# A change to a kernel

A Trainium2 kernel in raw Bass. Each change is traced through the code before it is run; then its result is given, and at the end why.

## The inputs

From the reference program:

~~~python
D_MODEL = 1024
BATCH = 1
SEQ = 1024
DEPTH = 1
CHUNK = 64
PLE_DIM = 256
EPS = 1e-6
LRU_WIDTH = D_MODEL // 2
LRU_BLOCKS = 8
LRU_BLOCK = LRU_WIDTH // LRU_BLOCKS
CONV_WIDTH = 4
LRU_C = 8.0
N_Q_HEADS = 8
N_KV_HEADS = 2
HEAD_DIM = 64
Q_GROUP = N_Q_HEADS // N_KV_HEADS
WINDOW = 128
WINDOW_CHUNKS = WINDOW // CHUNK
ATTN_WIDTH = N_Q_HEADS * HEAD_DIM
KV_WIDTH = N_KV_HEADS * HEAD_DIM
MIX_WIDTH = LRU_WIDTH + ATTN_WIDTH
IN_WIDTH = 2 * LRU_WIDTH + ATTN_WIDTH + 2 * KV_WIDTH
D_FF = 4 * D_MODEL
NEG_INF = -1e30
kernel_name = "hymba_rglru_swa_sink_alibi_block"
_drawn_inputs = setup_inputs
def setup_inputs(seed: int = 0) -> dict:
    key = jax.random.key(seed)
    ks = jax.random.split(key, 24)
    f32 = jnp.float32
    def nrm(k, shape, scale):
        return jax.random.normal(k, shape, f32) * scale
    def gain(k, shape):
        return 1.0 + 0.05 * jax.random.normal(k, shape, f32)
    a0 = jax.random.uniform(ks[10], (DEPTH, LRU_WIDTH), f32, 0.9, 0.999)
    base = a0 ** (1.0 / LRU_C)
    lam = jnp.log(base) - jnp.log1p(-base)
    return {
        "x": nrm(ks[0], (BATCH, SEQ, D_MODEL), 1.0),
        "p": nrm(ks[1], (DEPTH, BATCH, SEQ, PLE_DIM), 1.0),
        "g_mix": gain(ks[2], (DEPTH, D_MODEL)),
        "w_in": nrm(ks[3], (DEPTH, D_MODEL, IN_WIDTH), D_MODEL ** -0.5),
        "w_conv": nrm(ks[4], (DEPTH, CONV_WIDTH, LRU_WIDTH), CONV_WIDTH ** -0.5),
        "b_conv": nrm(ks[5], (DEPTH, LRU_WIDTH), 0.02),
        "w_lru_a": nrm(ks[6], (DEPTH, LRU_BLOCKS, LRU_BLOCK, LRU_BLOCK), LRU_BLOCK ** -0.5),
        "b_lru_a": nrm(ks[7], (DEPTH, LRU_WIDTH), 0.02),
        "w_lru_i": nrm(ks[8], (DEPTH, LRU_BLOCKS, LRU_BLOCK, LRU_BLOCK), LRU_BLOCK ** -0.5),
        "b_lru_i": nrm(ks[9], (DEPTH, LRU_WIDTH), 0.02),
        "lru_lambda": lam,
        "sinks": nrm(ks[11], (DEPTH, N_Q_HEADS), 0.5),
        "g_lru_out": gain(ks[12], (DEPTH, LRU_WIDTH)),
        "g_attn_out": gain(ks[13], (DEPTH, ATTN_WIDTH)),
        "w_out": nrm(ks[14], (DEPTH, MIX_WIDTH, D_MODEL), MIX_WIDTH ** -0.5),
        "g_ffn": gain(ks[15], (DEPTH, D_MODEL)),
        "w_ff1": nrm(ks[16], (DEPTH, D_MODEL, D_FF), D_MODEL ** -0.5),
        "w_ff2": nrm(ks[17], (DEPTH, D_FF, D_MODEL), D_FF ** -0.5),
        "g_ple": gain(ks[18], (DEPTH, D_MODEL)),
        "w_ple_gate": nrm(ks[19], (DEPTH, D_MODEL, D_MODEL), D_MODEL ** -0.5),
        "w_ple_proj": nrm(ks[20], (DEPTH, PLE_DIM, D_MODEL), PLE_DIM ** -0.5),
        "g_final": gain(ks[21], (D_MODEL,)),
    }
def setup_inputs(seed=0):
    import zlib
    import numpy as np
    out = dict(_drawn_inputs(seed))
    spreads = {}
    factors = {'b_lru_a': 21.369, 'b_lru_i': 8.0, 'g_ple': 25.929}
    for name, (base, spread) in spreads.items():
        noise = np.random.default_rng([zlib.crc32(name.encode()), seed]).standard_normal(out[name].shape)
        drawn = base * np.exp(spread * noise) if base else spread * noise
        out[name] = __import__('jax').numpy.asarray(drawn.astype(out[name].dtype))
    for name, factor in factors.items():
        out[name] = (out[name] * factor).astype(out[name].dtype)
    return out
~~~

## The kernel

This version passes the check below. Parts that the changes do not touch are left out, as marked.

~~~python
from contextlib import ExitStack
import numpy as np
import concourse.bass as bass
from concourse import mybir
F32 = mybir.dt.float32
F32R = mybir.dt.float32r
ALU = mybir.AluOpType
ACT = mybir.ActivationFunctionType
AX = mybir.AxisListType
P = 128
SEQ = 1024
D = 1024
KD = D // P
HALF = SEQ // 2
LRU = D // 2
LT = LRU // P
ATT = D // 2
HD = 64
# ... lines 19 to 22 left out
FF = 4 * D
# ... lines 24 to 27 left out
PAD = CHUNK
# ... lines 29 to 36 left out
GATE_PIECES = D // 256
PARTS = ((0, HALF), (HALF, HALF // 2), (HALF + HALF // 2, HALF // 2))
LAST = len(PARTS) - 1
# ... lines 40 to 50 left out
FIRST_FF = (1, 2, 0, 3)
GATE_AT = [7, 10, 13, 16]
H_MIX, H_LRU, H_ATT, H_PLE = 0, 16, 24, 32
SS_MIX, SS_LRU, SS_ATT, SS_FFN, SS_PLE, SS_FIN = 0, 2, 4, 6, 8, 10
SQ_TILES = [8, 8, 4, 4, 4, 4, 8, 8, 8, 8] + [12, 4, 4]
SQ_BY = [sum(SQ_TILES[:n + 1]) for n in range(len(SQ_TILES))]
RING = 2
GATE_TOKENS = (PARTS[0], (HALF, HALF), PARTS[1], PARTS[2])
CELLS = [(m, t) for t in (0, 1) for m in range(4)] + [(m, 0) for m in range(4, KD)] + [
    (m, t) for t in (2, 3) for m in range(4, KD)]
LATE_CELLS = [c for c in CELLS if c[1] > 0]
# ... lines 62 to 67 stand in the diff
WARM, WARM_END = 9, 7
VEC = {}
for _name, _n in (("g_mix", KD), ("w_conv", 4 * LT), ("b_conv", LT), ("b_lru_a", LT), ("b_lru_i", LT),
                  ("lru_lambda", LT), ("g_lru_out", LT), ("g_attn_out", LT), ("g_ffn", KD), ("g_ple", KD),
                  ("g_final", KD), ("sinks", 8)):
    VEC[_name] = slice(sum(v.stop - v.start for v in VEC.values()), sum(v.stop - v.start for v in VEC.values()) + _n)
NVEC = sum(v.stop - v.start for v in VEC.values())
def build(nc, x, p, vectors, gates_w, w_in, w_out, w_ff1, w_ff2, w_ple_gate, w_ple_proj, alibi, out):
    ctx = ExitStack()
    with ctx:
        KB = 1024
# ... lines 79 to 81 left out
        def sem(name):
            return ctx.enter_context(nc.semaphore(name))
        XT, HH, HL, WH, WL, ST = 0, 32 * KB, 64 * KB, 96 * KB, 112 * KB, 128 * KB
        T, Y, G, Q = 144 * KB, 160 * KB, 176 * KB, 192 * KB
        KV = 208 * KB
        xT = at("xT", XT, [P, KD, SEQ])
# ... lines 88 to 108 left out
        bias = at("bias", G + 12 * KB, [P, 512])
# ... lines 110 to 134 left out
        r_fin = at("r_fin", KV, [P, SEQ])
        sq2 = at("sq2", Q + 4 * KB, [P, RING, HALF])
        acc2 = at("acc2", KV + 4 * (PAD + SEQ), [P, SEQ])
# ... lines 138 to 143 left out
        for name, shape in (("r_mix", [P, SEQ]), ("ident", [P, P]), ("ones", [P, P]), ("vec", [P, NVEC]),
                            ("nsink", [P, 8]), ("eps", [P, 1]),
                            ("lam", [P, 6, LT]), ("nmax", [P, 2, 8]), ("smax", [P, 2, 8]),
# ... lines 147 to 151 left out
        r_mix, ident, ones, vec = (small[n] for n in ("r_mix", "ident", "ones", "vec"))
        relu = at("relu", KV + 2 * 4 * (PAD + SEQ), [P, 2, HALF])
        ones_r = at("ones_r", at_byte, [P, P], F32R)
        nsink, eps, lam = (small[n] for n in ("nsink", "eps", "lam"))
# ... lines 156 to 158 left out
        c_tanh, c_exp = lam[:, 4, :], lam[:, 5, :]
        bank = [ctx.enter_context(nc.psum_tensor(f"bank{i}", [P, HALF], F32)) for i in range(8)]
        x_in = [sem(f"x_in{i}") for i in range(8)]
        stage_in = [sem(f"stage_in{i}") for i in range(STAGES)]
        vec_in, gatew_in, bias_in, p_in = sem("vec_in"), sem("gatew_in"), sem("bias_in"), sem("p_in")
        pw_in, pw_high, pw_ready, pp_kept = sem("pw_in"), sem("pw_high"), sem("pw_ready"), sem("pp_kept")
        last_square = sem("last_square")
        first_w_in, first_x_in, last_done = sem("first_w_in"), sem("first_x_in"), sem("last_done")
        first_high, first_low = sem("first_high"), sem("first_low")
        out_ready = [sem(f"out_ready{k}") for k in range(KD)]
        out_done = [sem(f"out_done{pair}") for pair in range(KD // 2)]
        ones_ready, total_high, total_low = sem("ones_ready"), sem("total_high"), sem("total_low")
        consts, w_split, sq_used, p_ready, pool_chain = (
            sem(n) for n in ("consts", "w_split", "sq_used", "p_ready", "pool_chain"))
        main_done, gates_done, ss_done, vt_done, s_done, pt_done, o_done, ff1_done, ff2_done, gate_done, ple_done = (
            sem(n) for n in ("main_done", "gates_done", "ss_done", "vt_done", "s_done", "pt_done", "o_done",
                             "ff1_done", "ff2_done", "gate_done", "ple_done"))
        w_high, h_high, sq_done, rms_done, lam_exp, gates_sig, lru_tanh, lru_exp, lru_root = (
            sem(n) for n in ("w_high", "h_high", "sq_done", "rms_done", "lam_exp", "gates_sig", "lru_tanh",
                             "lru_exp", "lru_root"))
        gelu_done, vt_read, exp_done, pt0_read, u_high, pp_high, gate_sig, x_scaled = (
            sem(n) for n in ("gelu_done", "vt_read", "exp_done", "pt0_read", "u_high", "pp_high", "gate_sig",
                             "x_scaled"))
        dve_chain, lam_abs, lam_ready, h_ready, main_free, conv_done, lru_m2, state_done = (
            sem(n) for n in ("dve_chain", "lam_abs", "lam_ready", "h_ready", "main_free", "conv_done", "lru_m2",
                             "state_done"))
        y_done, y_normed, s_read, max_done, den_done, pt1_read, o_read, pads_ready = (
            sem(n) for n in ("y_done", "y_normed", "s_read", "max_done", "den_done", "pt1_read", "o_read",
                             "pads_ready"))
        att_normed, ffn_scaled, ffn_high, ffn_ready = (
            sem(n) for n in ("att_normed", "ffn_scaled", "ffn_high", "ffn_ready"))
        w1_in, w1_high, w1_split, s_made, w2_in, w2_high, w2_split, prod_done = (
            sem(n) for n in ("w1_in", "w1_high", "w1_split", "s_made", "w2_in", "w2_high", "w2_split", "prod_done"))
        p1_read, p5_read, u2_made, u3_made, c22_made, c12_made, c11_read, c21_made = (
            sem(n) for n in ("p1_read", "p5_read", "u2_made", "u3_made", "c22_made", "c12_made", "c11_read",
# ... lines 194 to 199 stand in the diff
        def half(hf):
            return slice(hf * HALF, (hf + 1) * HALF)
        def w1_quarter(ring, q):
            return ring[:, FF_FIRST % 2, :].rearrange("p (k m c) -> p k m c", k=KD, m=2)[
                :, LT * (q // 2):LT * (q // 2 + 1), q % 2, :]
        def left(i, w, c):
            return (w1_quarter(w, 0), c[:, 1], c[:, 0], w1_quarter(w, 1), c[:, 2], w1_quarter(w, 2),
                    w1_quarter(w, 3))[i]
        def right(i, h, t):
            return (h[:, 0:LT, half(1)], t[2], t[1], t[3], h[:, LT:KD, half(0)], h[:, LT:KD, half(1)], t[4])[i]
        def total_parts(n):
            tok = span(n)[0]
            if n < SS_PLE:
                return acc[:, tok], (att_total_hi if n < SS_FFN else ffn_total_hi)[:, tok], total_lo[:, tok]
            return acc2[:, tok], ple_total_hi[:, tok], total2_lo[:, tok]
        def total_rest(eng, n):
            src, hi, lo = total_parts(n)
            eng.wait_ge(total_high, SPLIT_SUMS.index(n) + 1)
            eng.tensor_tensor(lo, src, hi, ALU.subtract).then_inc(total_low, 1)
        def unit_tile(u):
            return ring_tile(sq, SQ_BY[SS_ATT - 1] + u)
# ... lines 221 to 265 left out
                eng.wait_ge(main_done, A0 + 12 + 4 * (n - IN_PIECES - 2))
        def tokens(part):
            return slice(PARTS[part][0], sum(PARTS[part]))
        def span(n):
            return (half(n % 2), HALF) if n < SS_FIN else (tokens(n - SS_FIN), PARTS[n - SS_FIN][1])
        def ring_tile(ring, q):
            return ring[:, q % RING, :] if q < SQ_BY[SS_FIN] else ring[:, q % RING, 0:PARTS[LAST][1]]
        def result(k, part):
            return xT[:, k, tokens(part)]
        def cell(q):
            m, t = CELLS[q]
# ... lines 277 to 286 stand in the diff
            q = SQ_BY[n] - SQ_TILES[n] + i
            if n >= 2 and i == 0:
                eng.wait_ge(ss_done, n - 1)
            eng.wait_ge(sq_done, q + 1)
            if q >= 1:
                eng.wait_ge(sq_used, q)
            dst, src = total[:, span(n)[0]], ring_tile(ring, q)
            if i == 0:
                eng.tensor_copy(dst, src).then_inc(sq_used, 1)
            else:
                eng.tensor_tensor(dst, dst, src, ALU.add).then_inc(sq_used, 1)
        block = ctx.enter_context(nc.Block())
        @block.sync
        def _(sp):
            def load_x(i):
                hf, k = i // 4, 2 * (i % 4)
                sp.dma_start(xT[:, k:k + 2, half(hf)], x.rearrange("(k p) t -> p k t", p=P)[:, k:k + 2, half(hf)]
                             ).then_inc(x_in[i], 16)
            def load_half(s, src):
                if s >= STAGES:
                    sp.wait_ge(w_split, s - STAGES + 1)
                sp.dma_start(stage[:, s % STAGES, :], src).then_inc(stage_in[s % STAGES], 16)
# ... lines 309 to 313 left out
            sp.dma_start(xT[:, 1, half(0)], x[P:2 * P, half(0)]).then_inc(x_in[0], 16)
# ... lines 315 to 326 left out
            sp.dma_start(bias[:, :], alibi).then_inc(bias_in, 16)
# ... lines 328 to 356 left out
            for part in range(LAST):
                for pair in range(KD // 2):
# ... lines 359 to 361 left out
                    sp.dma_start(out_tiles[:, k:k + 2, tokens(part)], result(slice(k, k + 2), part)
                                 ).then_inc(out_done[pair], 16)
            for run in SP_STORES:
                for k in range(run.start, run.stop):
                    sp.wait_ge(out_ready[k], LAST + 1)
                sp.dma_start(out_tiles[:, run, tokens(LAST)], result(run, LAST)).then_inc(last_done, 16)
            for pair in range(KD // 2):
                sp.wait_ge(out_done[pair], 16 * LAST)
            sp.wait_ge(last_done, 16 * (len(SP_STORES) + len(ACT_STORES)))
        @block.gpsimd
        def _(pool):
            pool.memset(ident[:, :], 0.0).then_inc(pool_chain, 1)
            pool.memset(ones[:, :], 1.0).then_inc(consts, 1)
            pool.memset(eps[:, :], EPS).then_inc(consts, 1)
            pool.wait_ge(pool_chain, 1)
            pool.affine_select(out=ident[:, :], in_=ident[:, :], compare_op=ALU.not_equal, fill=1.0,
# ... lines 378 to 387 left out
            def probs(u):
                pool.wait_ge(den_done, u + 1)
                e = prob[:, u % 2, :].rearrange("p (b k) -> p b k", k=P)
                pool.tensor_tensor(e, e, den[:, u % 2, :].unsqueeze(2).to_broadcast([P, 8, P]),
                                   ALU.mult).then_inc(p_ready, 1)
# ... lines 393 to 444 left out
            sums(SS_PLE, sq2, acc2)
# ... lines 446 to 450 left out
            sums(SS_PLE + 1, sq2, acc2)
            total_rest(pool, SS_PLE + 1)
            def final_add(q):
                m, t, tok, _ = cell(q)
                if m == 0:
                    pool.wait_ge(ss_done, SS_PLE + t + 1)
                pool.wait_ge(sq_done, SQ_BY[SS_FIN - 1] + q + 1)
                pool.wait_ge(sq_used, SQ_BY[SS_FIN - 1] + q)
                dst = acc2[:, tok]
                if m == 0:
                    pool.tensor_copy(dst, cell_square(q)).then_inc(sq_used, 1)
                else:
                    pool.tensor_tensor(dst, dst, cell_square(q), ALU.add).then_inc(sq_used, 1)
# ... lines 464 to 470 stand in the diff
        @block.tensor
        def _(pe):
            def passes(o, whi, wlo, hh, hl, first, last, onto=False):
                pe.matmul(o, whi, hh, start=first, stop=False, skip_group_check=onto)
                pe.matmul(o, whi, hl, start=False, stop=False, skip_group_check=onto)
                return pe.matmul(o, wlo, hh, start=False, stop=last, skip_group_check=onto)
            def group(g, n, kt, m, hf, k_h, h_first, ready, middle=None):
                cols = PIECE // kt
                o, before = main_bank(g)
                o = o[:, :]
                if before is not None:
                    pe.wait_ge(main_free, before + 1)
                for k in range(kt):
# ... lines 484 to 494 left out
                    last = passes(o, sl[0], sl[1], hh, hl, k == 0, k == kt - 1)
                last.then_inc(main_done, 1)
            def first_half():
# ... lines 498 to 510 left out
                for s in range(4):
# ... lines 512 to 514 left out
                    for k in range(4 * h + (s == 0), 4 * h + 4):
# ... lines 516 to 519 left out
                        for m in range(2):
                            c = k * 256 + m * P
                            last = passes(bank[2 * n + m][:, :], w_hi[:, n, c:c + P], w_lo[:, n, c:c + P],
                                          h_hi[:, k, half(0)], h_lo[:, k, half(0)], k == 0, k == KD - 1)
                            if k == KD - 1:
                                last.then_inc(main_done, 1)
                    if s == 2:
                        sum_rows(SS_MIX, acc, 7)
            def sum_rows(n, total, b):
                if n >= 1:
                    pe.wait_ge(rms_done, n)
                tok, width = span(n)
                if n in SPLIT_SUMS:
# ... lines 533 to 535 left out
                    pe.matmul(bank[b][:, 0:width], ones_r[:, :], hi, start=True, stop=False)
                    pe.matmul(bank[b][:, 0:width], ones_r[:, :], lo, start=False, stop=True).then_inc(ss_done, 1)
                else:
                    pe.wait_ge(sq_used, SQ_BY[n])
                    pe.matmul(bank[b][:, 0:width], ones[:, :], total[:, tok], start=True, stop=True
                              ).then_inc(ss_done, 1)
            def gates(j):
                pe.wait_ge(gatew_in, 16)
                pe.wait_ge(conv_done, j + 1)
                for hf in range(2):
# ... lines 546 to 550 left out
                    for i in range(2):
                        for n in range(2):
                            block = gate_block(0, n)
                            last = pe.matmul(bank[4 + 2 * hf + i][gate_block(i, n), :], gate_w[block, i, j, block],
                                             yl(j)[block, half(hf)], start=True, stop=True)
                        last.then_inc(gates_done, 1)
            def turn_v(i):
# ... lines 558 to 563 left out
                for c in range(4 * i, 4 * i + 4):
                    last = pe.transpose(bank[6 + i % 2][:, (c % 4) * P:(c % 4 + 1) * P],
                                        vT[:, c * CHUNK:c * CHUNK + P], ident[:, :])
                last.then_inc(vt_done, 1)
            def scores(u):
# ... lines 569 to 571 left out
                else:
                    pe.wait_ge(rms_done, SS_LRU + 2)
                for cp in range(2):
                    c = 2 * u + cp
                    for a in range(2):
                        for g in range(NKV):
                            r = slice(g * HD, (g + 1) * HD)
                            last = pe.matmul(bank[4 + g][:, (2 * cp + a) * P:(2 * cp + a + 1) * P],
                                             qT[r, c, 2 * a:2 * a + 2, :].rearrange("p a q -> p (a q)"),
                                             kT[r, c * CHUNK:c * CHUNK + P], start=True, stop=True)
                            if cp == 1 and a == 1:
                                last.then_inc(s_done, 1)
            def turn_p(u):
                pe.wait_ge(p_ready, u + 1)
                for g in range(NKV):
# ... lines 587 to 590 left out
                    for i in range(4):
                        last = pe.transpose(bank[6 + g][:, i * P:(i + 1) * P],
                                            prob[:, u % 2, (4 * g + i) * P:(4 * g + i + 1) * P], ident[:, :])
                    last.then_inc(pt_done, 1)
            def values(u):
# ... lines 596 to 601 left out
                for cp in range(2):
                    v, c = v_win(2 * u + cp)
                    for g in range(NKV):
                        last = pe.matmul(bank[3][g * HD:(g + 1) * HD, cp * 256:(cp + 1) * 256],
# ... lines 606 to 608 left out
                last.then_inc(o_done, 1)
            pe.wait_ge(consts, 1)
            for _ in range(WARM):
                pe.matmul(bank[7][:, 0:P], ones[:, :], ones[:, :], start=True, stop=True)
            pe.wait_ge(consts, 3)
            first_half()
            for g in range(4, IN_GROUPS):
# ... lines 616 to 619 left out
                if g == 7:
                    pe.wait_ge(rms_done, SS_MIX + 2)
# ... lines 622 to 655 left out
            def product(b, i):
# ... lines 657 to 666 left out
                for k in range(LT):
                    last = passes(o, whi[:, k, :], wlo[:, k, :], hh[:, k, :], hl[:, k, :], i < 4 and k == 0, k == LT - 1,
                                  i >= 4)
                last.then_inc(prod_done, 1)
            def ff2(b):
                for hf in range(2):
                    pe.wait_ge(u_ready, 4 * b + (2 * hf + 2 + RING_FREE))
                    for m in range(KD):
# ... lines 675 to 677 left out
                        for k in range(2):
                            c = k * D + m * P
                            hh, hl = u_hi[:, k, half(hf)], u_lo[:, k, half(hf)]
                            last = passes(o, w_hi[:, n2, c:c + P], w_lo[:, n2, c:c + P], hh, hl, k == 0, k == 1)
                        last.then_inc(ff2_done, 1)
            pe.sem_inc(relu_done, 4)
            pe.sem_inc(y_added, 4)
            pe.wait_ge(rms_done, SS_ATT + 2)
            pe.wait_ge(w_split, 2 * (FF_FIRST + 1))
            for hf in range(2):
# ... lines 688 to 690 left out
                for k, m in [(k, m) for k in range(KD) for m in range(2)]:
# ... lines 692 to 694 left out
                    last = passes(bank[FIRST_FF[2 * hf + m]][:, :], w_hi[:, n1, c:c + P], w_lo[:, n1, c:c + P],
                                  h_hi[:, k, half(hf)], h_lo[:, k, half(hf)], k == 0, k == KD - 1)
                    if k == KD - 1:
                        last.then_inc(ff1_done, 1)
                    if hf == 0 and m == 1 and k == 6:
                        sum_rows(SS_FFN + 1, acc, 7)
            pe.wait_ge(rms_done, SS_FFN + 2)
# ... lines 702 to 721 left out
            def gate(q, middle=None):
                m, t, tok, width = cell(q)
# ... lines 724 to 728 left out
                o = bank[GATE_BANKS[q % 4]][:, 0:width]
                for k in range(KD):
# ... lines 731 to 737 left out
                    last = passes(o, w_hi[:, slot(n), c:c + P], w_lo[:, slot(n), c:c + P],
                                  h_hi[:, k, tok], h_lo[:, k, tok], k == 0, k == KD - 1)
                last.then_inc(gate_done, 1)
            def project(j, m, tok, width):
# ... lines 742 to 755 left out
                for k in range(2):
                    c = k * D + m * P
                    last = passes(o[:, 0:width], pw_hi[:, c:c + P], pw_lo[:, c:c + P],
                                  pT_hi[:, k, tok], pT_lo[:, k, tok], k == 0, k == 1)
                last.then_inc(ple_done, 1)
# ... lines 761 to 763 left out
            sum_rows(SS_PLE, acc2, 4)
            for q in range(0, len(CELLS), 2):
                gate(q)
                gate(q + 1, (lambda: sum_rows(SS_FIN + 1, acc2, 4)) if q == 16 else None)
                for i in (q, q + 1):
                    m, t, tok, width = cell(i)
                    if t > 0:
                        project(KD + LATE_CELLS.index(CELLS[i]), m, tok, width)
                if q == 2:
                    sum_rows(SS_PLE + 1, acc2, 4)
                if q == 12:
                    sum_rows(SS_FIN, acc2, 4)
            n = SS_FIN + LAST
            tok, width = span(n)
# ... lines 778 to 791 stand in the diff
                n, h = place(s)
                act.wait_ge(stage_in[s % STAGES], stage_count(s))
                o = h * HP
                hi = w_hi[:, slot(n), o:o + HP]
                act.activation(hi, stage[:, s % STAGES, :], ACT.Copy).then_inc(w_high, 1)
            def stage_count(s):
                return 16 * (s // STAGES + 1)
            def split_high(i, src, scale, k, hf):
                dst = h_hi[:, k, half(hf)]
                if H_ATT <= i < H_PLE:
                    dst = by_chunk(dst)
                if scale is None:
                    act.activation(dst, src, ACT.Copy).then_inc(h_high, 1)
                else:
                    act.activation(dst, src, ACT.Copy, scale=scale).then_inc(h_high, 1)
            def square(q, ring, src):
                if q >= RING:
                    act.wait_ge(sq_used, q - RING + 1)
                act.activation(ring_tile(ring, q), src, ACT.Square).then_inc(sq_done, 1)
            def total_head(n):
                src, hi, _ = total_parts(n)
                act.wait_ge(sq_used, SQ_BY[n])
                act.activation(hi, src, ACT.Copy).then_inc(total_high, 1)
            def unit_square(u):
                act.wait_ge(o_read, u + 1)
                square(SQ_BY[SS_ATT - 1] + u, sq, qT[:, 2 * u:2 * u + 2, :, :].rearrange("p c j q -> p (c j q)"))
            def root(n, b, dst, width):
                act.wait_ge(ss_done, n + 1)
                tok, cols = span(n)
                act.activation(dst[:, tok], bank[b][:, 0:cols], ACT.Sqrt, bias=eps[:, 0:1],
                               scale=1.0 / width).then_inc(rms_done, 1)
            act.dma_start(xT[:, 0, half(0)], x[0:P, half(0)]).then_inc(first_x_in, 16)
            act.wait_ge(consts, 3)
            act.activation(lam[:, 2, :], ones[:, 0:LT], ACT.Square)
            act.wait_ge(first_w_in, 16)
            act.activation(w_hi[:, 0, 0:QP], stage[:, 0, 0:QP], ACT.Copy).then_inc(first_high, 1)
            act.wait_ge(vec_in, 16)
            act.wait_ge(first_x_in, 16)
            def mix_high(k, hf):
                if (k % 2 == 0) if hf or k > 1 else (k == 1):
                    act.wait_ge(x_in[4 * hf + k // 2], 16)
                split_high(H_MIX + KD * hf + k, xT[:, k, half(hf)], v_mix[:, k:k + 1], k, hf)
            def mix_square(k, hf):
                square(KD * hf + k, sq, xT[:, k, half(hf)])
# ... lines 836 to 838 left out
            act.activation(w_hi[:, 0, QP:HP], stage[:, 0, QP:HP], ACT.Copy).then_inc(w_high, 1)
# ... lines 840 to 855 left out
            for k in range(KD):
                mix_high(k, 1)
                mix_square(k, 1)
                if k == 3:
                    root(SS_MIX, 7, r_mix, D)
            root(SS_MIX + 1, 7, r_mix, D)
            act.wait_ge(lam_abs, 1)
            act.activation(lam[:, 1, :], lam[:, 0, :], ACT.Exp, scale=-1.0).then_inc(lam_exp, 1)
            def lru_gates(j):
                if j >= 1:
                    act.wait_ge(state_done, j)
                for hf in range(2):
                    for i, (dst, bv) in enumerate(((lru_r, v_ba), (lru_i, v_bi))):
                        act.wait_ge(gates_done, 4 * j + 2 * hf + i + 1)
                        if i == 0:
                            act.activation(dst[:, half(hf)], bank[4 + 2 * hf][:, :], ACT.Sigmoid,
                                           bias=bv[:, j:j + 1]).then_inc(gates_sig, 1)
                        else:
                            act.activation(dst[gate_block(0, 0), half(hf)], bank[5 + 2 * hf][gate_block(1, 0), :],
                                           ACT.Sigmoid, bias=bv[gate_block(0, 0), j:j + 1])
                            act.activation(dst[gate_block(0, 1), half(hf)], bank[5 + 2 * hf][gate_block(1, 1), :],
                                           ACT.Sigmoid, bias=bv[gate_block(0, 1), j:j + 1]).then_inc(gates_sig, 1)
                act.wait_ge(lam_ready, 1)
                act.wait_ge(gates_sig, 4 * j + 4)
                act.activation(lru_u[:, :], lru_r[:, :], ACT.Tanh, scale=c_tanh[:, j:j + 1]).then_inc(lru_tanh, 1)
                act.wait_ge(lru_tanh, j + 1)
                act.activation(lru_r[:, :], lru_r[:, :], ACT.Exp, scale=c_exp[:, j:j + 1]).then_inc(lru_exp, 1)
            act.activation(ones_r[:, :], ones[:, :], ACT.Copy).then_inc(ones_ready, 1)
            for g in range(IN_GROUPS):
# ... lines 885 to 891 left out
                if g - 1 in GATE_AT:
                    j = GATE_AT.index(g - 1)
                    act.wait_ge(lru_m2, j + 1)
                    act.activation(lru_u[:, :], lru_u[:, :], ACT.Sqrt).then_inc(lru_root, 1)
# ... lines 896 to 899 left out
                if g in (20, 21):
                    hf = g - 20
                    act.wait_ge(state_done, LT)
                    for j in range(LT):
                        act.wait_ge(y_done, j + 1)
                        square(SQ_BY[SS_LRU + hf] - 4 + j, sq, yl(j)[:, half(hf)])
                if g in (22, 23):
                    root(SS_LRU + g - 22, 5, r_lru, LRU)
                if 22 <= g < 26:
# ... lines 909 to 912 left out
                    act.activation(v[:, c:c + 4, :], bank[6 + i % 2][:, :].rearrange("p (c d) -> p c d", d=P), ACT.Copy
                                   ).then_inc(vt_read, 1)
            def exps(u):
                act.wait_ge(max_done, u + 1)
                for i in range(8):
                    e = prob[:, u % 2, i * P:(i + 1) * P]
                    act.activation(e, e, ACT.Exp, bias=nmax[:, u % 2, i:i + 1],
# ... lines 920 to 933 left out
            for u in range(UNITS):
# ... lines 935 to 937 left out
                act.activation(probT[:, 0:512], bank[6][:, :], ACT.Copy).then_inc(pt0_read, 1)
                if u == 0:
                    lru_high(1)
                if u == UNITS - 1:
                    act.wait_ge(pt_done, 2 * UNITS)
                    act.activation(probT[:, 512:1024], bank[7][:, :], ACT.Copy).then_inc(pt1_read, 1)
# ... lines 944 to 958 left out
                if u == 6:
                    root(SS_ATT, 4, r_mix, ATT)
# ... lines 961 to 967 left out
            root(SS_ATT + 1, 5, r_mix, ATT)
            def ffn_split(k, hf):
# ... lines 970 to 972 left out
                act.activation(h_hi[:, k, half(hf)], xT[:, k, half(hf)], ACT.Copy, scale=v_ffn[:, k:k + 1]
                               ).then_inc(ffn_high, 1)
            def ffn_scale(k, hf):
# ... lines 976 to 978 left out
                act.activation(raw_h(k, hf), xT[:, k, half(hf)], ACT.Copy, scale=v_ffn[:, k:k + 1]
                               ).then_inc(ffn_scaled, 1)
            def ffn_square(k, hf):
                act.wait_ge(main_free, A0 + 8 * hf + k + 1)
                square(SQ_BY[SS_FFN + hf] - 8 + k, sq, xT[:, k, half(hf)])
# ... lines 984 to 992 left out
            for k in range(KD):
# ... lines 994 to 1004 left out
                if k == 4:
                    act.wait_ge(w_split, 2 * (FF_FIRST + 1))
                    root(SS_FFN, 7, r_ffn, D)
# ... lines 1008 to 1012 left out
            root(SS_FFN + 1, 7, r_ffn, D)
# ... lines 1014 to 1023 left out
            def t_high_part(i):
                for k in range(LT):
# ... lines 1026 to 1028 left out
                    act.activation(t_hi[i][:, k, :], t_raw[i][:, k, :], ACT.Copy).then_inc(t_high[i], 1)
            def w1_high_part(b, i):
# ... lines 1031 to 1034 left out
                act.activation(left(i, w_hi, s_hi), left(i, w_raw, s_raw), ACT.Copy).then_inc(w1_high, 1)
            def hidden_high(b, i, src):
                act.wait_ge(u_scaled, 4 * b + (i - 3))
                act.activation(u_hi[:, (1, 0, 0, 1)[i], half((0, 0, 1, 1)[i])], src, ACT.Square).then_inc(u_high, 1)
                act.activation(src, src, ACT.Square).then_inc(u_sq, 1)
            def embedding_high():
                act.wait_ge(p_in, 16)
                for i in range(4):
                    act.activation(pT_hi[:, i % 2, half(i // 2)], pT[:, i % 2, half(i // 2)], ACT.Copy
                                   ).then_inc(pp_high, 1)
                act.wait_ge(pw_in, 32)
                for h in range(2):
                    o = slice(h * HP, (h + 1) * HP)
                    act.activation(pw_hi[:, o], pw_raw[:, o], ACT.Copy).then_inc(pw_high, 1)
            def ff_block(b, last=False):
# ... lines 1050 to 1052 left out
                act.activation(relu[:, 0, :], bank[0][:, :], ACT.Copy).then_inc(p1_read, 1)
                act.wait_ge(w2_in, 32 * b)
                for h in range(2):
                    o = slice(h * HP, (h + 1) * HP)
                    act.activation(w_hi[:, (FF_FIRST + 1) % 2, o], w_raw[:, (FF_FIRST + 1) % 2, o], ACT.Copy
                                   ).then_inc(w2_high, 1)
                act.wait_ge(prod_done, done + 3)
                act.activation(relu[:, 1, :], bank[3][:, :], ACT.Copy).then_inc(p5_read, 1)
# ... lines 1061 to 1063 left out
                act.activation(late[:, 0, :], bank[0][:, :], ACT.Copy).then_inc(c11_read, 1)
                hidden_high(b, 2, late[:, 0, :])
                hidden_high(b, 3, late[:, 1, :])
                if last:
# ... lines 1068 to 1085 left out
            def ple_high(k, hf):
                act.wait_ge(y_added, 4 + 16 * (FF_BLOCKS - 1) + KD * hf + k + 1)
                split_high(H_PLE + KD * hf + k, xT[:, k, half(hf)], v_ple[:, k:k + 1], k, hf)
                square(SQ_BY[SS_PLE + hf] - 8 + k, sq2, xT[:, k, half(hf)])
            def keep(m):
                act.wait_ge(ple_done, m + 1)
                act.activation(kept[:, m, :], bank[m % 4][:, :], ACT.Copy).then_inc(pp_kept, 1)
# ... lines 1093 to 1106 left out
            root(SS_PLE, 4, r_mix, D)
# ... lines 1108 to 1113 left out
            def final_square(q):
                m, _, tok, _ = cell(q)
                act.wait_ge(x_gated, 2 * (q + 1))
                act.wait_ge(sq_used, SQ_BY[SS_FIN - 1] + q - 1)
                act.activation(cell_square(q), xT[:, m, tok], ACT.Square).then_inc(sq_done, 1)
            def final_scale(k):
                if k < KD - 1:
                    act.wait_ge(sq_done, SQ_BY[SS_FIN - 1] + CELLS.index((k, 1 if k < 4 else 3)) + 1)
                else:
                    act.wait_ge(last_square, 1)
                x_k = xT[:, k, tokens(LAST)]
                act.activation(scaled(k), x_k, ACT.Copy, scale=v_fin[:, k:k + 1]).then_inc(x_scaled, 1)
            for q in range(len(CELLS)):
                if q in (14, 17):
                    root(SS_FIN + (q == 17), 4, r_fin, D)
# ... lines 1129 to 1131 left out
                if q == 3:
                    root(SS_PLE + 1, 4, r_mix, D)
                if q in (5, 7):
                    act.wait_ge(gate_done, q + 1)
                    gate_high(GATE_FIRST + 2 + (q == 7))
                if q == len(CELLS) - 1:
                    act.activation(lam[:, 2, :], ones[:, 0:LT], ACT.Sqrt)
                    final_square(q - 1)
                    final_scale(KD - 2)
                elif q % 2 == 1:
                    final_square(q - 1)
                    final_square(q)
# ... lines 1144 to 1151 stand in the diff
                act.dma_start(out.rearrange("(k p) t -> p k t", p=P)[:, run, tokens(LAST)], result(run, LAST)
                              ).then_inc(last_done, 16)
        @block.vector
        def _(dve):
            chained = [0]
            def link(ins):
                chained[0] += 1
                ins.then_inc(dve_chain, 1)
                dve.wait_ge(dve_chain, chained[0])
            def split_low(i, src, scale, k, hf):
# ... lines 1162 to 1165 left out
                if scale is None:
                    dve.tensor_tensor(o, src, hi, ALU.subtract).then_inc(h_ready, 1)
                else:
                    dve.scalar_tensor_tensor(out=o, in0=src, scalar=scale, in1=hi, op0=ALU.mult,
# ... lines 1170 to 1177 left out
            def invert(n, dst):
                dve.wait_ge(rms_done, n + 1)
                link(dve.reciprocal(dst[:, span(n)[0]], dst[:, span(n)[0]]))
            def evac(g):
# ... lines 1182 to 1191 left out
                src, r = main_bank(g)[0][:, :], r_mix[:, half(hf)]
                if n >= 5:
                    src, r = by_chunk(src), by_chunk(r)
                dve.tensor_tensor(dst, src, r, ALU.mult).then_inc(main_free, 1)
            def decay():
                dve.wait_ge(lam_exp, 1)
                e, z, z2, s = lam[:, 1, :], lam[:, 2, :], lam[:, 3, :], lam[:, 0, :]
                link(dve.tensor_scalar(z, e, 2.0, None, ALU.add))
                link(dve.reciprocal(z, z))
                link(dve.tensor_tensor(z, z, e, ALU.mult))
                link(dve.tensor_tensor(z2, z, z, ALU.mult))
                link(dve.tensor_scalar(s, z2, 1.0 / 15.0, None, ALU.mult))
                for d in (13.0, 11.0, 9.0, 7.0, 5.0, 3.0):
                    link(dve.scalar_tensor_tensor(out=s, in0=s, scalar=1.0 / d, in1=z2, op0=ALU.add, op1=ALU.mult))
                link(dve.scalar_tensor_tensor(out=s, in0=s, scalar=1.0, in1=z, op0=ALU.add, op1=ALU.mult))
                link(dve.tensor_scalar(e, v_lam, -1.0, 0.0, ALU.mult, ALU.max))
                link(dve.scalar_tensor_tensor(out=s, in0=s, scalar=2.0, in1=e, op0=ALU.mult, op1=ALU.add))
                dve.tensor_scalar(c_tanh, s, 4.0, None, ALU.mult).then_inc(dve_chain, 1)
                chained[0] += 1
                dve.wait_ge(dve_chain, chained[0])
                dve.tensor_scalar(c_exp, s, -8.0, None, ALU.mult).then_inc(lam_ready, 1)
            def conv(j):
# ... lines 1214 to 1217 left out
                link(dve.tensor_scalar(o, x_j, v_conv[:, 12 + j:13 + j], v_bconv[:, j:j + 1], ALU.mult, ALU.add))
                for s in (1, 2, 3):
                    c = 4 * (3 - s) + j
                    ins = dve.scalar_tensor_tensor(out=o[:, s:], in0=x_j[:, 0:SEQ - s], scalar=v_conv[:, c:c + 1],
                                                   in1=o[:, s:], op0=ALU.mult, op1=ALU.add)
# ... lines 1223 to 1226 left out
            def decays(j):
                dve.wait_ge(lru_exp, j + 1)
                link(dve.scalar_tensor_tensor(out=lru_u[:, :], in0=lru_r[:, :], scalar=1.0, in1=lru_u[:, :],
                                              op0=ALU.add, op1=ALU.mult))
                link(dve.tensor_scalar(lru_r[:, :], lru_u[:, :], -1.0, 1.0, ALU.mult, ALU.add))
                link(dve.scalar_tensor_tensor(out=lru_u[:, :], in0=lru_r[:, :], scalar=1.0, in1=lru_u[:, :],
                                              op0=ALU.add, op1=ALU.mult))
# ... lines 1234 to 1236 left out
                link(dve.tensor_tensor(yl(j), lru_i[:, :], yl(j), ALU.mult))
            def states(j):
                dve.wait_ge(lru_root, j + 1)
                link(dve.tensor_tensor(yl(j), yl(j), lru_u[:, :], ALU.mult))
                dve.tensor_tensor_scan(yl(j), lru_r[:, :], yl(j), 0.0, ALU.mult, ALU.add).then_inc(state_done, 1)
# ... lines 1242 to 1247 left out
            def mix_low(k, hf):
                split_low(H_MIX + KD * hf + k, xT[:, k, half(hf)], v_mix[:, k:k + 1], k, hf)
# ... lines 1250 to 1270 left out
            dve.scalar_tensor_tensor(out=lam[:, 0, :], in0=v_lam, scalar=-1.0, in1=v_lam, op0=ALU.mult,
                                     op1=ALU.max).then_inc(lam_abs, 1)
            link(dve.tensor_scalar(nsink[:, :], sink, -1.0, None, ALU.mult))
# ... lines 1274 to 1289 left out
            def multiply_y(j):
                dve.wait_ge(gelu_done, j + 1)
                dve.wait_ge(state_done, j + 1)
                dve.tensor_tensor(yl(j), yl(j), gl[:, j, :], ALU.mult).then_inc(y_done, 1)
            def norm_y(hf):
                for j in range(LT):
                    dve.wait_ge(sq_done, SQ_BY[SS_LRU + hf] - 3 + j)
                    dve.scalar_tensor_tensor(out=yl(j)[:, half(hf)], in0=yl(j)[:, half(hf)],
                                             scalar=v_lru[:, j:j + 1], in1=r_lru[:, half(hf)],
                                             op0=ALU.mult, op1=ALU.mult).then_inc(y_normed, 1)
# ... lines 1300 to 1303 left out
            def softmax_front(u):
# ... lines 1305 to 1307 left out
                for g in range(NKV):
                    dve.wait_ge(s_done, 2 * u + g + 1)
                    dve.scalar_tensor_tensor(
                        out=s[:, g * 512:(g + 1) * 512].rearrange("p (c k) -> p c k", c=2),
                        in0=bank[4 + g][:, :].rearrange("p (c k) -> p c k", c=2), scalar=HD ** -0.5,
                        in1=bias[:, g * 256:(g + 1) * 256].unsqueeze(1).to_broadcast([P, 2, 256]),
                        op0=ALU.mult, op1=ALU.add).then_inc(s_read, 1)
# ... lines 1315 to 1322 left out
                link(dve.scalar_tensor_tensor(out=nm, in0=nm, scalar=-1.0, in1=nsink[:, :], op0=ALU.mult,
                                              op1=ALU.min))
                dve.tensor_tensor(sm, sink, nm, ALU.add).then_inc(max_done, 1)
            def softmax_sum(u):
# ... lines 1327 to 1329 left out
                dve.reciprocal(d, d).then_inc(den_done, 1)
# ... lines 1331 to 1334 left out
            def add_l(g):
                n, hf, m = g // 8, (g % 8) // 4, g % 4
                dve.wait_ge(main_done, L0 + g + 1)
                dst = xT[:, 4 * n + m, half(hf)]
# ... lines 1339 to 1364 left out
            def unit_sum(u):
                q, c = SQ_BY[SS_ATT - 1] + u, 2 * CHUNK
                if u % 4 == 0:
                    dve.wait_ge(ss_done, SS_ATT - 1 + u // 4)
# ... lines 1369 to 1373 left out
            def att_norm(hf, tiles=range(LT)):
                for j in tiles:
                    dve.wait_ge(sq_done, SQ_BY[SS_ATT + hf])
# ... lines 1377 to 1428 left out
            def ffn_low(k, hf):
                dve.wait_ge(ffn_high, KD * hf + k + 1)
                dve.scalar_tensor_tensor(out=h_lo[:, k, half(hf)], in0=xT[:, k, half(hf)], scalar=v_ffn[:, k:k + 1],
                                         in1=h_hi[:, k, half(hf)], op0=ALU.mult, op1=ALU.subtract
# ... lines 1433 to 1462 left out
            def first_relu(j):
# ... lines 1464 to 1466 left out
                dve.scalar_tensor_tensor(out=relu[:, j % 2, :], in0=bank[FIRST_FF[j]][:, :], scalar=0.0,
                                         in1=r_ffn[:, half(j // 2)], op0=ALU.max, op1=ALU.mult
# ... lines 1469 to 1497 left out
            def relu_scale(c, hf):
                return dve.scalar_tensor_tensor(out=c, in0=c, scalar=0.0, in1=r_ffn[:, half(hf)], op0=ALU.max,
                                                op1=ALU.mult).then_inc(u_scaled, 1)
            def strassen_low(b, i, src):
# ... lines 1502 to 1504 left out
                dve.tensor_tensor(u_lo[:, m, half(hf)], src, u_hi[:, m, half(hf)], ALU.subtract
# ... lines 1506 to 1535 left out
            def add_ff(b, q):
                hf, m = q // KD, q % KD
                dve.wait_ge(ff2_done, 16 * b + (q + 1))
                dst = xT[:, m, half(hf)]
# ... lines 1540 to 1575 left out
            for q in range(16):
# ... lines 1577 to 1586 left out
                elif q >= KD:
                    k = q - KD
                    split_low(H_PLE + k, xT[:, k, half(0)], v_ple[:, k:k + 1], k, 0)
            for i in range(6):
                split_low(H_PLE + KD + i, xT[:, i, half(1)], v_ple[:, i:i + 1], i, 1)
            invert(SS_PLE, r_mix)
            def gate_scale(q):
                _, _, tok, width = cell(q)
# ... lines 1595 to 1597 left out
                dve.tensor_tensor(gt[:, q % 2, 0:width], bank[GATE_BANKS[q % 4]][:, 0:width], r_mix[:, tok], ALU.mult
                                  ).then_inc(gate_scaled, 1)
            def gate_add(q):
                m, t, tok, width = cell(q)
                g, x_q = gt[:, q % 2, 0:width], xT[:, m, tok]
# ... lines 1603 to 1606 left out
                else:
                    j = KD + LATE_CELLS.index(CELLS[q])
                    dve.wait_ge(ple_done, j + 1)
                    projected = bank[2 + j % 2][:, 0:width]
                dve.tensor_tensor(g, projected, g, ALU.mult).then_inc(x_gated, 1)
                dve.wait_ge(x_gated, 2 * q + 1)
                dve.tensor_tensor(x_q, x_q, g, ALU.add).then_inc(x_gated, 1)
            def out_tile(k, part):
                dve.scalar_tensor_tensor(out=result(k, part), in0=xT[:, k, tokens(part)], scalar=v_fin[:, k:k + 1],
                                         in1=r_fin[:, tokens(part)], op0=ALU.mult, op1=ALU.mult
                                         ).then_inc(out_ready[k], 1)
            for q in range(0, len(CELLS), 2):
                gate_scale(q)
                if q == 0:
                    for i in range(6, KD):
                        split_low(H_PLE + KD + i, xT[:, i, half(1)], v_ple[:, i:i + 1], i, 1)
                if q == 14:
                    invert(SS_FIN, r_fin)
                if q == 16:
                    for k in (2, 3, 4):
                        out_tile(k, 0)
                if q == 18:
                    for k in (6, 7):
                        out_tile(k, 0)
                    for k in (0, 1):
                        out_tile(k, 1)
                gate_scale(q + 1)
                if q == 16:
                    invert(SS_FIN + 1, r_fin)
# ... lines 1636 to 1638 left out
                    invert(SS_PLE + 1, r_mix)
                if q in (4, 6):
                    for h in range(2):
                        w_low(2 * (GATE_FIRST + 2 + (q == 6)) + h)
                if q == 14:
                    for k in (0, 1):
                        out_tile(k, 0)
                if q == 16:
                    out_tile(5, 0)
            q = len(CELLS) - 1
            x_last = xT[:, cell(q)[0], cell(q)[2]]
# ... lines 1650 to 1661 stand in the diff
                                  ).then_inc(out_ready[k], 1)
def kernel(**inputs):
    import concourse.bacc as bacc
    from concourse.bass_utils import run_bass_kernel_spmd
    f = {n: np.asarray(a) for n, a in inputs.items()}
    def pieces(w, kt):
        rows, cols = w.shape
        c = PIECE // kt
        w = w.reshape(rows // (kt * P), 2, kt // 2, P, cols // c, c)
        return np.ascontiguousarray(w.transpose(0, 4, 1, 3, 2, 5).reshape(-1, 2, P, HP))
# ... lines 1672 to 1706 left out
    out = nc.dram_tensor("out_x", (D, SEQ), F32, kind="ExternalOutput").ap()
    build(nc, out=out, **args)
    r = run_bass_kernel_spmd(nc, [{f"in_{n}": a for n, a in arrays.items()}], core_ids=[0])
    return np.ascontiguousarray(r.results[0]["out_x"].T).reshape(1, SEQ, D)
~~~

## The check

Each version is built for the chip and then run in the instruction-level simulator with its race detector on. The run must end, and the outputs must be finite and agree with the reference within bounds. A version can fail by a data race, a semaphore race, a deadlock, NaN or inf, wrong values, a read of memory that it has not written, or a refusal by the build. The simulator fills memory that was never written with NaN and refuses most reads of bytes that still belong to an earlier tile.

## Change 1, to the kernel above

~~~diff
--- before.py
+++ after.py
@@ -62,6 +62,7 @@
 GATE_BANKS = (0, 1, 5, 6)
 SP_STORES, ACT_STORES = (slice(0, 2), slice(4, 6)), (slice(2, 4), slice(6, 8))
 POOL_OUT, DVE_OUT = (6, 7), range(6)
+LAST_HALVES = PARTS[LAST][1] // P
 RING_FREE = 2
 SPLIT_SUMS = (SS_ATT, SS_ATT + 1, SS_FFN, SS_PLE, SS_PLE + 1)
 PRODUCTS = 7
@@ -194,6 +195,8 @@
                              "c21_made"))
         t_made, t_high, t_ready = ({i: sem(f"{n}{i}") for i in (1, 2, 3, 4)} for n in ("t_made", "t_high", "t_ready"))
         u_scaled = sem("u_scaled")
+        fin_diagonal, fin_spread, fin_kept = (sem(n) for n in ("fin_diagonal", "fin_spread", "fin_kept"))
+        fin_column = lam[:, 3, 0:LAST_HALVES]
         relu_done, u_sq, u_ready, y_added, pp_ready, gate_scaled, x_gated, fin_ready = (
             sem(n) for n in ("relu_done", "u_sq", "u_ready", "y_added", "pp_ready", "gate_scaled", "x_gated",
                              "fin_ready"))
@@ -277,10 +280,10 @@
             first, width = GATE_TOKENS[t]
             return m, t, slice(first, first + width), width
         def scaled(k):
-            width = PARTS[LAST][1]
-            if k in POOL_OUT:
-                return xT[:, k, tokens(LAST)]
-            return bank[(7, 0, 1)[k // 2]][:, k % 2 * width:(k % 2 + 1) * width]
+            return xT[:, k, tokens(LAST)]
+        def fin_diag(c):
+            first = tokens(LAST).start + c * P
+            return r_fin[:, first:first + P]
         def cell_square(q):
             return sq2[:, (SQ_BY[SS_FIN - 1] + q) % RING, 0:cell(q)[3]]
         def add_square(eng, n, i, ring, total):
@@ -464,7 +467,7 @@
             for q in range(len(CELLS) - 2):
                 final_add(q)
             pool.wait_ge(x_scaled, KD)
-            pool.wait_ge(fin_ready, 1)
+            pool.wait_ge(fin_kept, 1)
             for k in POOL_OUT:
                 pool.tensor_tensor(result(k, LAST), xT[:, k, tokens(LAST)], r_fin[:, tokens(LAST)], ALU.mult
                                    ).then_inc(out_ready[k], 1)
@@ -778,14 +781,24 @@
             pe.wait_ge(gate_scaled, len(CELLS) - 1)
             pe.wait_ge(sq_used, SQ_BY[n] - 2)
             pe.wait_ge(rms_done, n)
-            pe.matmul(bank[4][:, 0:width], ones[:, :], acc2[:, tok], start=True, stop=False)
+            def column_sums(c, src, first, last):
+                return pe.matmul(bank[4][:, c:c + 1], src[:, c * P:(c + 1) * P], ones[:, 0:1], start=first, stop=last,
+                                 skip_group_check=True)
+            for c in range(LAST_HALVES):
+                column_sums(c, acc2[:, tok], True, False)
             for _ in range(WARM_END):
                 pe.matmul(bank[5][:, 0:P], ones[:, :], ones[:, :], start=True, stop=True)
             pe.wait_ge(sq_done, SQ_BY[n] - 1)
-            pe.matmul(bank[4][:, 0:width], ones[:, :], ring_tile(sq2, SQ_BY[n] - 2), start=False, stop=False)
+            for c in range(LAST_HALVES):
+                column_sums(c, ring_tile(sq2, SQ_BY[n] - 2), False, False)
             pe.wait_ge(last_square, 1)
-            pe.matmul(bank[4][:, 0:width], ones[:, :], ring_tile(sq2, SQ_BY[n] - 1), start=False, stop=True
-                      ).then_inc(ss_done, 1)
+            for c in range(LAST_HALVES):
+                last = column_sums(c, ring_tile(sq2, SQ_BY[n] - 1), False, True)
+            last.then_inc(ss_done, 1)
+            for c in range(LAST_HALVES):
+                pe.wait_ge(fin_diagonal, c + 1)
+                pe.matmul(bank[6][:, c * P:(c + 1) * P], ones[:, :], fin_diag(c), start=True, stop=True
+                          ).then_inc(fin_spread, 1)
         @block.scalar
         def _(act):
             def high(s):
@@ -1144,8 +1157,12 @@
                 if 16 <= q < 19:
                     for k in (2 * (q - 16), 2 * (q - 16) + 1):
                         final_scale(k)
-            root(SS_FIN + LAST, 4, r_fin, D)
+            act.wait_ge(ss_done, SS_FIN + LAST + 1)
+            act.activation(fin_column, bank[4][:, 0:LAST_HALVES], ACT.Sqrt, bias=eps[:, 0:1], scale=1.0 / D
+                           ).then_inc(rms_done, 1)
             final_scale(KD - 1)
+            act.wait_ge(fin_spread, LAST_HALVES)
+            act.activation(r_fin[:, tokens(LAST)], bank[6][:, 0:PARTS[LAST][1]], ACT.Copy).then_inc(fin_kept, 1)
             for run in ACT_STORES:
                 for k in range(run.start, run.stop):
                     act.wait_ge(out_ready[k], LAST + 1)
@@ -1650,12 +1667,16 @@
             dve.wait_ge(x_gated, 2 * (q + 1))
             dve.wait_ge(sq_used, SQ_BY[SS_FIN - 1] + q - 1)
             dve.tensor_tensor(cell_square(q), x_last, x_last, ALU.mult).then_inc(last_square, 1)
-            for k in range(2, KD):
+            for k in range(2, KD - 1):
                 out_tile(k, 1)
             dve.wait_ge(rms_done, SS_FIN + LAST + 1)
-            r_last = r_fin[:, tokens(LAST)]
-            dve.reciprocal(r_last, r_last).then_inc(fin_ready, 1)
+            dve.reciprocal(fin_column, fin_column).then_inc(fin_ready, 1)
             dve.wait_ge(fin_ready, 1)
+            for c in range(LAST_HALVES):
+                dve.tensor_scalar(fin_diag(c), ident[:, :], fin_column[:, c:c + 1], None, ALU.mult).then_inc(fin_diagonal, 1)
+            out_tile(KD - 1, 1)
+            dve.wait_ge(fin_spread, LAST_HALVES)
+            r_last = bank[6][:, 0:PARTS[LAST][1]]
             dve.wait_ge(x_scaled, KD - 2)
             for k in DVE_OUT:
                 dve.tensor_tensor(result(k, LAST), scaled(k), r_last, ALU.mult
~~~

### Trace

1. Hunks in order.
- Constant: `LAST_HALVES = PARTS[LAST][1] // P` = 256 // 128 = 2.
- Semaphores `fin_diagonal`, `fin_spread` and `fin_kept`; `fin_column = lam[:, 3, 0:2]`.
- `scaled(k)` is now always `xT[:, k, 768:1024]`; banks 7, 0 and 1 drop out. `fin_diag(c)` is 128 columns of `r_fin` from 768 + 128c.
- Pool waits on `fin_kept` instead of `fin_ready`.
- PE: the three row sums into bank 4 become six one-column matmuls, plus two spreads into bank 6.
- ScalarE: the root goes to `fin_column`, and a new copy takes bank 6 to `r_fin`.
- VectorE: reciprocal of the column, two diagonals, `out_tile(KD - 1, 1)` moved later, `r_last` in bank 6.

2. Arithmetic of the new form. `column_sums` has `src[:, c*P:(c+1)*P]` stationary and `ones[:, 0:1]` moving, so output row j is the sum over partitions of token j, shape [128, 1]. The spread multiplies all-ones by a diagonal and gives every row value j in column j. Both products are what the norm needs. Operands are fp32 in SBUF and outputs fp32 in PSUM. `acc2[:, tok]` is 256 wide. `SQ_BY[12]` is 76 and `SQ_BY[10]` is 68, so ring tiles 74 and 75 are cut to 256 columns. Shapes hold.

3. Does accumulation in bank 4 survive two columns? Run it.
- `for c in range(LAST_HALVES): column_sums(c, acc2[:, tok], True, False)`.
- c=0 has start true: it clears the bits of bank 4 in all four quadrants, writes column 0 and sets that column's bit.
- c=1 also has start true. The Trainium skill's PSUM page says the clear covers the whole 2 KiB bank over every quadrant written, bits only and not data. Column 0's bit is now clear with its data in place; column 1 is written and its bit set.
- Ring tile 74, c=0, start false: column 0's bit is clear, so the product overwrites the `acc2` sum and sets the bit.
- Ring tile 74, c=1: the bit is set, so it adds.
- Ring tile 75 adds to both.

4. What is lost? PE waits `sq_used` at `SQ_BY[n] - 2` = 74, so `acc2` holds the squares of m = 0..5 for tokens 768..1023. Column 0 ends with only m = 6 and 7, two of eight tiles. Column 1 has all eight. For tokens 768 to 895 the mean square is about a quarter of the true value, the root about half, and the outputs about twice too large. The value is finite. `skip_group_check=True` only removes a group check; it does not change the bits. No later line restores column 0. The warm matmuls write bank 5 and do not touch it.

5. Bank 4's earlier user: `pe.wait_ge(rms_done, n)` with n = 12 covers the root for `SS_FIN + 1`. ScalarE reads bank 4 only after `ss_done` 13, carried by the last matmul, and TensorE matmuls complete in order. This closes.

6. Is bank 6 free for the spread? `GATE_BANKS[19 % 4]` is 6, and the PE wait `gate_scaled` ≥ 19 does not cover gate 19. However, the spread waits for `fin_diagonal`, issued by VectorE after `dve.wait_ge(x_gated, 2 * (q + 1))` with q = 19. That value follows the final gate's product, which consumes the scaled tile. The wait on `x_gated` closes it.

7. In-place scaling of `xT`. ScalarE scales k = 0..5 at q = 16..18. k = 4 needs cell 16's square, produced at q = 17; k = 5 needs cell 17's, produced then too. k = 6 follows `final_square(18)`, k = 7 waits for `last_square`. VectorE waits `x_scaled` ≥ 6 and takes k = 0..5; Pool waits 8. Parts 0 and 1 use other token columns. No stray reader appears.

8. `fin_column` shares bytes with z2 of `decay()`, last used before `lam_ready`; ScalarE consumed that long before. Root, reciprocal (`rms_done` 13), then `fin_ready` before the pointer scalar is read: each link is waited for. `ident` is written at the start and stays in its own allocation.

9. `r_fin[:, 768:1024]`: VectorE writes the diagonals, PE reads them after `fin_diagonal` c+1, ScalarE overwrites after `fin_spread` 2, Pool reads after `fin_kept`. Ordered.

10. Do ScalarE and VectorE meet on bank 6? ScalarE copies it after `fin_spread` 2, and VectorE reads it after the same value plus `x_scaled` 6. Nothing orders these two reads. The Trainium skill's PSUM page counts read against read in one bank and quadrant as a collision on the chip. Whether the simulator objects to two reads is not shown. This remains a possible conflict.

11. Does moving `out_tile(KD - 1, 1)` disturb `out_ready[7]`? Formerly it preceded the reciprocal whose `fin_ready` released Pool. Now Pool's increment depends on the diagonals, PE and ScalarE, but not on this tile. A store wait for part 1 at value 2 could formally be met by part 0 plus Pool's increment. The exact wait is in lines 359 to 361, left out. In time, VectorE issues the tile straight after the diagonals, while Pool is three engines further on, so the usual order stays right. This is an open semaphore hazard that depends on the schedule or on a strict detector.

12. Deadlock: VectorE's `last_square` feeds PE, PE feeds ScalarE's root, that feeds the reciprocal and diagonals, these feed the spread, and the spread feeds ScalarE, VectorE and Pool. ScalarE's `final_scale(7)` needs only `last_square`. There is no cycle, and the counts 2, 1 and 13 are reached.

13. Weighing: the second start in bank 4 spoils 128 tokens on every schedule. The unordered `out_ready[7]` increments and the paired bank 6 reads are possible earlier reports if the detector is strict about them. The certain fault ranks first, so the forecast is finite output that is wrong by about a factor of two for tokens 768 to 895.

Verdict before the run: it gives wrong values (chance of passing: 4 in 100).

### Result

The version failed with a data race.

~~~text
PsumBankConflict: PSUM bank conflict (core 0): DVE READ(bank6) and the earlier Activation READ(bank6) both use PSUM bank 6, partitions 0-31, and nothing orders them: the earlier instruction is Activation instruction #713 and engine DVE is only synchronized with Activation instructions through #711.
Prior Instruction I-4564 : ACT Activation wait:S[fin_spread]>=2 out=[dt.float32@r_fin_100_set+768:[[1024, 128], [1, 256]]] in=[dt.float32@bank6_set:[[512, 128], [1, 256]], 0, 1, 0] func=ActivationFunctionType.Copy  update:S[fin_kept]++1
Current Instruction I-5900 : DVE TensorTensor wait:S[x_scaled]>=6 out=[dt.float32@xT_49_set+768:[[8192, 128], [1, 256]]] in=[dt.float32@xT_49_set+768:[[8192, 128], [1, 256]], dt.float32@bank6_set:[[512, 128], [1, 256]]] op=AluOpType.mult  update:S[out_ready0]++1
~~~

## Trying a fix

Step 10: Activation #713, the copy that increments `fin_kept`, and DVE I-5900 both read bank 6, while DVE is synchronized only through Activation #711. Waiting for `fin_kept` orders them. The patch also mends the second start of steps 3 and 4 and the `out_ready[7]` increments of step 11.

~~~diff
--- before.py
+++ after.py
@@ -470,4 +470,5 @@
             pool.wait_ge(fin_kept, 1)
             for k in POOL_OUT:
+                pool.wait_ge(out_ready[k], LAST)
                 pool.tensor_tensor(result(k, LAST), xT[:, k, tokens(LAST)], r_fin[:, tokens(LAST)], ALU.mult
                                    ).then_inc(out_ready[k], 1)
@@ -786,5 +787,5 @@
                                  skip_group_check=True)
             for c in range(LAST_HALVES):
-                column_sums(c, acc2[:, tok], True, False)
+                column_sums(c, acc2[:, tok], c == 0, False)
             for _ in range(WARM_END):
                 pe.matmul(bank[5][:, 0:P], ones[:, :], ones[:, :], start=True, stop=True)
@@ -1676,5 +1677,5 @@
                 dve.tensor_scalar(fin_diag(c), ident[:, :], fin_column[:, c:c + 1], None, ALU.mult).then_inc(fin_diagonal, 1)
             out_tile(KD - 1, 1)
-            dve.wait_ge(fin_spread, LAST_HALVES)
+            dve.wait_ge(fin_kept, 1)
             r_last = bank[6][:, 0:PARTS[LAST][1]]
             dve.wait_ge(x_scaled, KD - 2)
~~~

VectorE now reads bank 6 after ScalarE's copy. Only column 0 starts bank 4; column 1 finds its bit clear and overwrites, then both accumulate. Pool's last increment follows both VectorE tiles of the same `out_ready`, so a store wait at 2 counts those alone. ScalarE's copy does not depend on the later VectorE work, so no cycle appears. A hidden fault in left-out lines remains the main risk. Chance of passing: 88 in 100.

The patched version passed the check.

The pass confirms that the three hunks together satisfy the check; it proves neither the start-flag hunk nor the Pool wait alone, and the patched version was not run on a chip. The `fin_kept` wait cures the collision and gives up the overlap of ScalarE's copy with VectorE's multiplications. The forecast's "a store wait at 2" is a guess at left-out lines 359 to 361. The bank-wide clear of step 3 supports the start-flag hunk.

## Why change 1 failed

The Trainium skill's PSUM page decides the case: two engines need an order per bank and quadrant, reads against reads included. Before the change both final readers took the root from SBUF, in `r_fin`, and VectorE alone read the scaled tiles in banks 7, 0 and 1. A chip would be exposed too: the page measured this pairing raising the collision error and mostly returning wrong data.

The trace in hindsight. Step 10 had the exact pair, then left it open: "Whether the simulator objects to two reads is not shown." The stated check has a race detector, and the PSUM page counts reads, so the pair deserved more weight. Step 13 then called it "possible", though the missing wait is missing on every schedule. The run stopped at it with no word on the outputs.

Step 2's counts are wrong, and steps 3 and 4 carry them on (ring tiles 74 and 75, and the `sq_used` wait of 74). `SQ_BY[10]` is 76 and `SQ_BY[12]` is 84, so the ring tiles are 82 and 83 and the `sq_used` wait is 82. The conclusions there survive.

The lost partial sum of steps 3 and 4 follows from the bank-wide clear, but no result shown confirms it. In the patched version only column 0 starts bank 4, so its bit is not cleared again. Step 11's `out_ready[7]` hazard rests on a wait in left-out lines. The patched version makes Pool wait for both VectorE increments before it adds its own, so a wait for 2 would count only those two.

To carry over. When a change lets two engines access one PSUM bank and quadrant, reads included and whatever the addresses, look for a wait or a chain of waits that orders the two accesses, since a shared producer does not order them. Rank such an unordered pair ahead of a wrong value that appears only when outputs are compared.
